# A change to a kernel

A Trainium2 kernel in raw Bass. Each change is traced through the code before it is run; then its result is given, and at the end why.

## The inputs

From the reference program:

~~~python
D_MODEL = 1024
BATCH = 1
SEQ = 128
DEPTH = 2
DEC_BATCH = 1
DEC_SEQ = 256
PAST_LEN = 128
GRID_W = 64
C_CONV = 256
CONV_W = 31
C_FNO = 256
FNO_GROUPS = 4
FNO_GW = C_FNO // FNO_GROUPS
N_HEADS = 8
HEAD_DIM = 64
C_RWKV = N_HEADS * HEAD_DIM
G_RANK = 128
W_RANK = 64
A_RANK = 64
N_DIR = 2
N_BRANCH = 3
D_FF = 2816
N_EXPERTS = 8
TOP_K = 2
D_FF_E = 1408
N_DENSE = (DEPTH + 1) // 2
N_MOE = DEPTH // 2
RMS_EPS = 1e-6
LN_EPS = 1e-5
GN_EPS = 64e-5
OFF_CONV = 0
OFF_FNO = OFF_CONV + 2 * C_CONV
OFF_RWKV = OFF_FNO + C_FNO
N_SHIFT = 3 * C_RWKV + G_RANK + N_DIR * (W_RANK + A_RANK)
OFF_GATE = OFF_RWKV + N_SHIFT
D_IN = OFF_GATE + N_BRANCH * D_MODEL
kernel_name = "hybrid_conv_fnet_rwkv7_diffusion_step"
~~~

The reference program's inputs, by name, type and shape:

~~~text
x_prompt: float32 [1, 128, 1024]
x_sample: float32 [1, 256, 1024]
state_rwkv: float32 [1, 2, 2, 8, 64, 64]
c: float32 [1, 1024]
c_ctx: float32 [1024]
norm1: float32 [2, 1024]
norm2: float32 [2, 1024]
w_ada: float32 [2, 1024, 6144]
b_ada: float32 [2, 6144]
w_in: float32 [2, 1024, 5760]
dw_w: float32 [2, 31, 256]
dw_b: float32 [2, 256]
conv_ln_g: float32 [2, 256]
conv_ln_b: float32 [2, 256]
w_conv_out: float32 [2, 256, 1024]
w_fno_out: float32 [2, 256, 1024]
shift_mu: float32 [2, 1920]
g_up: float32 [2, 128, 512]
dec_w0: float32 [2, 2, 512]
dec_up: float32 [2, 2, 64, 512]
iclr_a0: float32 [2, 2, 512]
iclr_up: float32 [2, 2, 64, 512]
k_k: float32 [2, 512]
k_a: float32 [2, 512]
r_k: float32 [2, 8, 64]
gn_g: float32 [2, 512]
gn_b: float32 [2, 512]
w_rwkv_out: float32 [2, 512, 1024]
w_o: float32 [2, 1024, 1024]
ffn_w_gate: float32 [1, 1024, 2816]
ffn_w_up: float32 [1, 1024, 2816]
ffn_w_down: float32 [1, 2816, 1024]
w_router: float32 [1, 1024, 8]
b_router: float32 [1, 8]
moe_w_gate: float32 [1, 8, 1024, 1408]
moe_w_up: float32 [1, 8, 1024, 1408]
moe_w_down: float32 [1, 8, 1408, 1024]
final_norm: float32 [1024]
~~~

## The kernel

This version passes the check below. Parts that the changes do not touch are left out, as marked.

~~~python
from contextlib import ExitStack
import numpy as np
import concourse.bass as bass
from concourse import mybir
P = 128
DM, DEPTH = 1024, 2
TP, TS = 128, 256
T = TP + TS
SEG = ((0, TP), (TP, T))
KD = DM // P
GRID, CONV_W = 64, 31
CC, CF, CR = 256, 256, 512
HD, NH = 64, 8
# ... lines 14 to 23 left out
NE, DE, KE = 8, 1408, 11
CHUNKS = ((0, 512), (512, 512), (1024, 384))
DOWN = ((0, 4), (4, 4), (8, 3))
GATHER_AT = (29, 32)
E_PIECES = [(which, 2 * k, 2, c0, n) for c0, n in CHUNKS for which in ("moe_w_gate", "moe_w_up") for k in range(KD // 2)]
E_PIECES += [("moe_w_down", k, 1, 0, DM) for k in range(KE - 1)]
# ... lines 30 to 35 stand in the diff
NJOB = 16
DECAY = float(np.exp(-0.5))
F32 = mybir.dt.float32
FILL = 4
F32R = mybir.dt.float32r
I32 = mybir.dt.int32
# ... lines 42 to 45 left out
def tables():
    i = np.arange(P)
    out = {}
    out["ident"] = np.eye(P)
    out["ones"] = np.ones((P, P))
    out["before"] = (i[:, None] < i[None, :]) * 1.0
    out["iota"] = np.tile(np.arange(P), (P, 1))
    out["code"] = np.tile(np.arange(24), (P, 1))
# ... lines 54 to 83 left out
    at, n = {}, 0
    for k, v in tables().items():
        at[k] = (n, v.shape[1])
        n += v.shape[1]
    return at, n
VEC = {
# ... lines 90 to 95 left out
R_CW, R_RK, R_CNT, R_SL, R_FL, R_PS, R_JL, R_TM = 180, 252, 276, 284, 356, 372, 388, 408
# ... lines 97 to 113 left out
def e_transposes(pe, s, transpose, psum, eprod, i, c):
    pe.wait_ge(s("e_prod"), i * 3 + 3 + c + 1)
    if c == 2:
        pe.wait_ge(s("e_pT_rest"), i * 3 + 1)
    k0, kn = DOWN[c]
    for k in range(kn):
        last = transpose(psum[6 + c % 2][:, k * P:(k + 1) * P], eprod[:, (k0 + k) * P:(k0 + k + 1) * P])
    last.then_inc(s("e_pT_full"), 1)
def e_turned(psum, parts_, c):
# ... lines 123 to 130 stand in the diff
def build(nc, dram, outs, marks):
    yp, ys, new_state = outs
    tcol, ncols = table_columns()
    with ExitStack() as ctx:
        TOTAL = 52992 - 80
        base = (nc.sbuf_base + 31) // 32 * 32
        ctx.enter_context(nc.sbuf_tensor("arena", [P, TOTAL], F32))
        psum = [ctx.enter_context(nc.psum_tensor(f"bank{i}", [P, 512], F32)) for i in range(8)]
        used = {}
        def cut(name, start, n):
            used[name] = (start, start + n)
            assert start + n <= TOTAL, (name, start + n)
            return nc.alloc_sbuf_tensor_at(name, [P, n], F32, offset=base + 4 * start, align_bytes=4)[:, :]
        def parts(name, w, k, *starts):
            return [nc.alloc_sbuf_tensor_at(f"{name}_{part}", [P, k * w], F32R, offset=base + 4 * start, align_bytes=4)[:, :]
# ... lines 146 to 160 left out
        hT = cut("hT", o, KD * T).rearrange("p (k t) -> p k t", k=KD); o += KD * T
        low_end = o
        second = cut("second", o, ncols - n_first); o += ncols - n_first
        RING, SLOT = 6, 4 * 256
# ... lines 165 to 176 left out
        BK = cut("BK", o, 2 * NM * T).rearrange("p (k m t) -> p k m t", k=2, m=NM)
# ... lines 178 to 214 left out
        at_ = lambda name: used[name][0]
        merged = [cut(f"merged{k}", at_("Tt") + (4 + k) * T if k < 4 else at_("kk") + (k - 4) * T, T) for k in range(KD)]
        h_parts = {
# ... lines 218 to 220 left out
            "merged": parts("merged", T, KD, at_("z"), at_("z") + KD * T),
            "prod": parts("prod", T, KF, at_("z"), ffn_at),
        }
        assert at_("z") + 2 * KD * T <= used["cvT"][1]
        NSLOT = 3
        w_parts = [parts(f"weights{i}", P, 4, at_("St") + 1024 * i, at_("St") + 1024 * i + 512) for i in range(NSLOT)]
        o = low_end
        htok = cut("htok", o, 3 * DM).rearrange("p (j d) -> p j d", j=3)
        hT_parts = parts("htoken", DM, 3, o, o + 3 * DM); o += 6 * DM
        hG = parts("hG", P, KD, o, o + DM); o += 2 * DM
        eprod = cut("eprod", o, DE); o += DE
        ey = [p_[:, 0, :] for p_ in parts("ey", DM, 1, o, o + DM)]; o += 2 * DM
        eprodT = parts("eprodT", P, KE, o, o + DE); o += 2 * DE
        sel, selT = parts("sel", P, 3, o, o + 3 * P); o += 6 * P
# ... lines 235 to 240 stand in the diff
        brt = cut("brt", o, 8); o += 8
        yacc = cut("yacc", used["hT"][0], 3 * DM).rearrange("p (j d) -> p j d", j=3)
        o = (o + 7) // 8 * 8
        e_raw = [cut(f"e_raw{i}", o + i * DM, DM) for i in range(E_RAW)]; o += E_RAW * DM
        e_w = [[p[:, 0, :] for p in parts(f"e_w{i}", DM, 1, o + 2 * i * DM, o + (2 * i + 1) * DM)] for i in range(E_PARTS)]
        assert o + 2 * E_PARTS * DM <= TOTAL
# ... lines 247 to 249 left out
        ident, ones, heads, before, iota = (tab(k) for k in ("ident", "ones", "heads", "before", "iota"))
# ... lines 251 to 275 left out
        def sem(name):
            if name not in sems:
                sems[name] = Sem(name)
            return sems[name]
        def at(name, *key):
            return sem(name).h, marks.get((name,) + key, 1)
        class Counts:
            def __init__(self, steps):
                self.steps = steps
            def up(self, name, *key, by=1):
                s = sem(name)
                s.n += by
                marks[(name,) + key] = s.n
                if by == 1:
                    self.last = (s.h, s.n)
                return s.h, by
            def step(self):
                return self.up(self.steps)
            def read(self, *job):
                name = f"bank_free{marks.get(('bank',) + job, 0)}"
                self.last = at(name, *job)
                return sem(name).h, 1
            def fill(self, *job):
                return self.up(f"bank_full{marks[('bank',) + job]}", *job)
            def latest(self):
                return self.last
        def bank(*job):
            return psum[marks.get(("bank",) + job, 0)]
        def filled(*job):
            return at(f"bank_full{marks.get(('bank',) + job, 0)}", *job)
        def drained(*job):
            return at(f"bank_free{marks.get(('bank',) + job, 0)}", *job)
# ... lines 308 to 372 left out
        def _(sp):
            S = Counts("sync_step")
            for n, (key, (src, k, w), last) in enumerate(blocks):
                if key[0] == "z" and key[2:] == (0, 0):
                    l = key[1]
                    if l > 0:
                        sp.wait_ge(*filled("gup", l - 1, 3))
                    for i, src_ in enumerate((dram["dec_up"][l].rearrange("d r c -> (d r) c"),
                                              dram["iclr_up"][l].rearrange("d r c -> (d r) c"), dram["g_up"][l])):
                        sp.dma_start(low[:, i, :], src_).then_inc(*S.up("low_in", l, by=16))
                if n >= RING:
                    prev = blocks[n - RING][2]
                    if blocks[n - RING][0] in last_piece:
                        sp.wait_ge(*at("rest_ready", *last_piece[blocks[n - RING][0]]))
                    elif prev[0] == "ada":
                        sp.wait_ge(*at("block_used", *prev))
                    else:
                        sp.wait_ge(*filled(*prev))
                dst = ring[n % RING][:, 0:k * w].rearrange("p (k n) -> p k n", k=k)
                sp.dma_start(dst, src).then_inc(*S.up(f"block_in{n % RING}", *key, by=16))
            sp.wait_ge(*at("h2_ready", 1))
            sp.wait_ge(*filled("o", 1, 7))
            sp.wait_ge(*at("out_stored", "state", 1, 1))
            def expert_weights(e, job):
                for n, (name, k0, kn, c0, w) in enumerate(E_PIECES):
                    if n >= E_RAW and job is None:
                        sp.wait_ge(sem("e_rest").h, n - E_RAW + 1)
                    elif n >= E_RAW:
                        sp.wait_ge(sem("e_rest").h, job * NPC + n - E_RAW + 1)
                    elif job is not None:
# ... lines 403 to 421 stand in the diff
                marks[(f"bank_free{b}",) + job] = uses[b]
                prev_job[b] = job
            def begin(*job, use=None):
                b = jobs[0] % 4 if use is None else use
                jobs[0] += use is None
                marks[("bank",) + job] = b
                if b in prev_job:
                    pe.wait_ge(*at(f"bank_free{b}", *prev_job[b]))
                used_for(b, *job)
                return psum[b]
            def transpose(out, src, n=P):
                return pe.transpose(out, src, ident[0:n, 0:n])
            def mm(out, lhsT, rhs, start, stop):
                return pe.matmul(out, lhsT, rhs, start=start, stop=stop)
# ... lines 436 to 441 left out
            def vectors(l):
# ... lines 443 to 446 left out
                last.then_inc(*E.fill("vec", l))
            vectors(0)
            pe.wait_ge(*at("x_in"))
            for k in range(KD):
# ... lines 451 to 453 left out
                last.then_inc(*E.fill("xt", k))
# ... lines 455 to 457 left out
            def norm_sum(l, which):
# ... lines 459 to 463 left out
                last.then_inc(*E.fill("norm", l, which))
# ... lines 465 to 476 left out
            def dense(job, phase, l, first=False):
# ... lines 478 to 489 left out
                last.then_inc(*E.fill(*job))
# ... lines 491 to 513 left out
            for l in range(DEPTH):
# ... lines 515 to 588 left out
                for d in range(2):
# ... lines 590 to 595 left out
                    for cp in range(NCP):
                        for i in range(3 if d == 0 else 2):
                            b = begin("tok", l, d, cp, i)
                            for m in range(NM):
                                src = (BK[:, i, m, :] if i < 2 else z[:, 8 + m, :])[:, cp * P:(cp + 1) * P]
# ... lines 601 to 711 left out
                    for cp in range(NCP):
# ... lines 713 to 727 left out
                        last.then_inc(*E.fill("Y", l, d, cp))
                    b = begin("sf", l, d)
                    pe.wait_ge(*drained("S", l, d, 1 - d))
                    for m in range(NM):
                        last = transpose(b[0:64, m * P:(m + 1) * P], Sfin[:, m, :])
                    last.then_inc(*E.fill("sf", l, d))
# ... lines 734 to 736 left out
                def gates(pos, src, kn):
                    b_ = BRANCHES[pos]
                    for m in range(KD):
# ... lines 740 to 743 left out
                        tile(b[:, 0:T], lambda k: wb(k, m % 2), lambda k: src[:, k, :], kn).then_inc(*E.fill("br", l, b_, m))
# ... lines 745 to 747 left out
                for m in range(2):
                    pe.wait_ge(*drained("fno2", l, m))
# ... lines 750 to 752 left out
                for cp in range(NCP):
# ... lines 754 to 758 left out
                    last.then_inc(*E.fill("yt", l, cp))
                for m in range(NM):
# ... lines 761 to 763 left out
                    mm(b[:, 0:T], heads, tmp4[1][:, m * T:(m + 1) * T], True, True).then_inc(*E.fill("bon", l, m))
                for m in range(NM):
                    b = begin("gup", l, m)
                    mm(b[:, 0:T], low[:, 2, m * P:(m + 1) * P], z[:, 12, :], True, True).then_inc(*E.fill("gup", l, m))
                for m in range(NM):
                    pe.wait_ge(*drained("gup", l, m))
# ... lines 770 to 775 left out
                if l % 2 == 0:
# ... lines 777 to 781 left out
                    for i in range(KF):
                        pe.wait_ge(*at("prod_rest", l, i))
                        for half in range(2):
                            key = ("fd", l, i, half)
                            pe.wait_ge(*at("rest_ready", *key))
                            for m in range(4):
                                last = three(psum[4 * half + m][:, 0:T], w_parts[piece_at[key] % NSLOT], h_parts["prod"], m, i, i == 0, i == KF - 1)
# ... lines 789 to 810 stand in the diff
                for i in range(j + 1):
                    mm(b[:, j * NE:(j + 1) * NE], before if i == j else ones, ch[:, i * NE:(i + 1) * NE], i == 0, i == j)
# ... lines 813 to 824 stand in the diff
                wr, wl = e_w[n % E_PARTS]
                for k in range(kn):
                    for c0 in range(0, w, 512):
                        cols_ = slice(k * w + c0, k * w + min(w, c0 + 512))
                        out, start, stop = k_out(k0 + k, c0)
                        out = out[:, 0:cols_.stop - cols_.start]
                        mm(out, x[0][:, k0 + k, :], wr[:, cols_], start, False)
                        mm(out, x[1][:, k0 + k, :], wr[:, cols_], False, False)
                        last = mm(out, x[0][:, k0 + k, :], wl[:, cols_], False, stop)
                last.then_inc(s("e_used"), 1)
            def gather(part):
                for k in range(KD):
                    b = psum[2 - 2 * part + k // 4]
# ... lines 838 to 841 left out
            def slots(i):
                for j in range(3):
                    transpose(psum[4][:, j * P:(j + 1) * P], sel[:, j, :].bitcast(F32))
                for j in range(3):
                    last = mm(psum[5][:, 0:1], sel[:, j, :].bitcast(F32), wsel[:, j:j + 1], j == 0, j == 2)
                last.then_inc(s("e_selT_full"), 1)
            def scatter(i, n_):
                j, half = divmod(n_, 2)
                if n_ == 0:
                    pe.wait_ge(s("e_ey"), i * 2 + 2)
                if n_ >= 2:
                    pe.wait_ge(s("e_sc_done"), i * 6 + n_ - 1)
                cols_ = slice(half * 512, (half + 1) * 512)
# ... lines 855 to 864 stand in the diff
                for c in range(3):
                    pe.wait_ge(s("e_prod"), i * 3 + 3 + (1 if c == 2 else 0))
                    if c == 1:
                        slots(i)
                    for n in range(c * CHUNK_PIECES, (c + 1) * CHUNK_PIECES):
                        which = int(E_PIECES[n][0] == "moe_w_up")
                        e_piece(i, n, hG, lambda k, c0: (psum[2 * (c % 2) + which], k == 0, k == KD - 1))
                        if 2 <= n < 8:
                            scatter(i, n - 2)
                    if c > 0:
                        e_transposes(pe, s, transpose, psum, eprod, i, c - 1)
                for n in range(3 * CHUNK_PIECES, NPC):
                    k0 = E_PIECES[n][1]
# ... lines 878 to 885 left out
                    if n == GATHER_AT[0]:
                        pe.wait_ge(s("e_sel"), i + 2)
# ... lines 888 to 895 left out
            for k in range(KD):
# ... lines 897 to 899 left out
                last.then_inc(*E.fill("ey", k))
            norm_sum(DEPTH, 0)
            pe.wait_ge(*at("h_ready", DEPTH))
            for j in range(3):
                for half in range(2):
# ... lines 905 to 907 left out
                    last.then_inc(*E.fill("yo", j, half))
        @block.scalar
        def _(act):
            E = Counts("act_step")
            a = act.activation
            act.dma_start(first, dram["tables"][:, 0:n_first]).then_inc(*E.up("first_in", by=16))
            def rows_in(l):
                for g in (2 * l, 2 * l + 1):
                    r = 0
                    for name, n in VEC["AB"[g % 2]] + (SHARED if g == 0 else ()):
                        src = dram[name] if r >= sum(n_ for _, n_ in VEC["AB"[g % 2]]) else dram[name][l]
                        act.dma_start(rows[r:r + n, g, :], flat(src).rearrange("(r c) -> r c", c=P))\
                            .then_inc(*E.up(f"rows_in{l}", by=16))
                        r += n
            rows_in(0)
            for j in range(3):
                src = dram["x_prompt"][0] if j == 0 else dram["x_sample"][0][(j - 1) * P:j * P, :]
                act.dma_start(xin[:, j, :], src).then_inc(*E.up("x_in", by=16))
            for l in range(1, DEPTH):
                rows_in(l)
            act.dma_start(second, dram["tables"][:, n_first:ncols]).then_inc(*E.up("second_in", by=16))
            def load_state(l):
                sti = st_in.rearrange("p (h k) -> p h k", h=NH)
                for d in range(2):
                    act.dma_start(sti[64 * d:64 * d + 64, :, :], dram["state_rwkv"][0, l, d].rearrange("h v k -> v h k"))\
                        .then_inc(*E.up("st_in", l, by=16))
# ... lines 934 to 972 left out
            def convert(n):
                key, block, raw, _ = pieces[n]
# ... lines 975 to 978 left out
                if n >= NSLOT:
                    prev, _, _, job = pieces[n - NSLOT]
# ... lines 981 to 1009 left out
            for l in range(DEPTH):
# ... lines 1011 to 1021 left out
                for m in range(6):
                    ahead("cf", l, m)
                    act.wait_ge(*filled("cf", l, m))
                    src = bank("cf", l, m)[:, 0:T]
# ... lines 1026 to 1072 left out
                for d in range(2):
# ... lines 1074 to 1077 left out
                    for cp in range(NCP):
                        for i in range(3 if d == 0 else 2):
                            act.wait_ge(*filled("tok", l, d, cp, i))
                            dst = tok[:, i, cp, :] if i < 2 else vtok[:, cp, :]
# ... lines 1082 to 1098 left out
                    for i, step in enumerate(steps(d)):
# ... lines 1100 to 1103 left out
                        a(Wb[i % 2][q, :], bank("W", l, d, i)[q, :], ACT.Copy).then_inc(*E.read("W", l, d, i))
                    if d == 0:
                        for cp in range(NCP):
                            act.wait_ge(*filled("Y", l, d, cp))
                            a(Y[:, cp, :], bank("Y", l, d, cp)[:, :], ACT.Copy).then_inc(*E.read("Y", l, d, cp))
# ... lines 1109 to 1112 left out
                    a(so, bank("sf", l, d)[0:64, :], ACT.Copy).then_inc(*E.read("sf", l, d))
                    act.wait_ge(*E.latest())
                    act.dma_start(new_state[0, l, d].rearrange("h v k -> v h k"), so.rearrange("p (h k) -> p h k", h=NH))\
                        .then_inc(*E.up("out_stored", "state", l, d, by=16))
# ... lines 1117 to 1121 left out
                for i in range(3 * KD):
# ... lines 1123 to 1127 left out
                    elif i >= 8:
                        act.wait_ge(*drained("br", l, BRANCHES[0], m))
                    a(gsig(i), bank("gate", l, b_, m)[:, 0:T], ACT.Sigmoid).then_inc(*E.read("gate", l, b_, m))
                    if i == 0:
                        act.wait_ge(*drained("cln", l, 0))
# ... lines 1133 to 1136 left out
                    if i == 3:
# ... lines 1138 to 1141 left out
                        a(cq[:, 0, :], bank("cln", l, 1)[:, 0:T], ACT.Sqrt, bias=eps[1e-5], scale=1.0 / CC)\
                            .then_inc(*E.read("cln", l, 1))
# ... lines 1144 to 1146 left out
                    if b_ == 2 and m == 1 and l + 1 < DEPTH:
                        for i in range(NM):
                            act.wait_ge(*drained("gup", l, i))
                        ada_copies(l + 1, (0,))
                    if b_ == 2 and m > 0:
                        act.wait_ge(*at("gated", l, 2, m - 1))
                        a(h_parts["merged"][0][:, m - 1, :], merged[m - 1], ACT.Copy).then_inc(*E.up("m_rounded", l, m - 1))
                act.wait_ge(*at("gated", l, 2, KD - 1))
                a(h_parts["merged"][0][:, KD - 1, :], merged[KD - 1], ACT.Copy).then_inc(*E.up("m_rounded", l, KD - 1))
# ... lines 1156 to 1163 left out
                if l % 2 == 0:
                    for m in range(KF + 1):
                        if m < KF:
                            ahead("fg", l, m)
                            act.wait_ge(*filled("fg", l, m))
                            if m >= 3:
                                act.wait_ge(*drained("fu", l, m - 3))
                            a(fsig[m % 3], bank("fg", l, m)[:, 0:T], ACT.Sigmoid).then_inc(*E.up("fsig_ready", l, m))
                            ahead("fu", l, m)
                        if m > 0:
                            act.wait_ge(*drained("fu", l, m - 1))
                            a(h_parts["prod"][0][:, m - 1, :], fprod[(m - 1) % 3], ACT.Copy)\
                                .then_inc(*E.up("prod_rounded", l, m - 1))
# ... lines 1177 to 1193 stand in the diff
                    a(hG[part][:, 4 * h:4 * h + 4, :], psum[2 - 2 * part + h][:, :].rearrange("p (k s) -> p k s", k=4), ACT.Copy)\
# ... lines 1195 to 1216 stand in the diff
                    a(esig[:, 0:n], psum[2 * (c % 2)][:, 0:n], ACT.Sigmoid).then_inc(s("e_sig"), 1)
                    if c == 0:
                        act.wait_ge(s("e_selT_full"), i + 1)
                        a(selT, psum[4][:, 0:3 * P].rearrange("p (j s) -> p j s", j=3), ACT.Copy).then_inc(s("e_selT"), 1)
# ... lines 1221 to 1233 stand in the diff
            squares(DEPTH, 0)
            root(DEPTH, 0)
            for j in range(3):
                for half in range(2):
                    act.wait_ge(*filled("yo", j, half))
                    a(htok[:, j, half * 512:(half + 1) * 512], bank("yo", j, half)[:, :], ACT.Copy)\
                        .then_inc(*E.read("yo", j, half))
                act.wait_ge(*E.latest())
                dst = yp[0] if j == 0 else ys[0][(j - 1) * P:j * P, :]
                act.dma_start(dst, htok[:, j, :]).then_inc(*E.up("out_stored", "y", j, by=16))
        @block.vector
        def _(dve):
            E = Counts("dve_step")
            tt, ts, stt = dve.tensor_tensor, dve.tensor_scalar, dve.scalar_tensor_tensor
            M, A, SUB = ALU.mult, ALU.add, ALU.subtract
# ... lines 1249 to 1253 left out
            def normed(l, which, scale=None):
                dve.wait_ge(*drained("norm", l, which))
                dve.reciprocal(rs, rs).then_inc(*E.step())
                dve.wait_ge(*E.latest())
                dst = hT if scale is None else sq
# ... lines 1259 to 1277 left out
            def residual(job, l, gate, which):
                for m in range(KD):
                    src = bank(*job(m)) if job(m)[0] != "fdown" else psum[m]
# ... lines 1281 to 1288 left out
                    if job(m)[0] == "fdown":
                        if m < 4:
                            ins.then_inc(sem(f"bank_free{m}").h, 1)
                        else:
                            ins.then_inc(*E.up("fdown_done", l))
                    else:
                        ins.then_inc(*E.read(*job(m)))
            def rest(phase, l, g, src):
                dve.wait_ge(*at("x_rounded", phase, l, g))
                xr, xl = (p[:, 2 * g:2 * g + 2, :] for p in h_parts[phase])
                tt(xl, src, xr.bitcast(F32), SUB).then_inc(*E.up("x_parts", phase, l, g))
# ... lines 1300 to 1323 left out
            for l in range(DEPTH):
# ... lines 1325 to 1370 left out
                def taps(n):
                    for i in range(done_taps[0], min(done_taps[0] + n, 2 * CONV_W)):
                        j, m = divmod(i, 2)
                        dst = cvT[:, m, :].rearrange("p (r t) -> p r t", t=GRID)
                        src, w = glu[:, m, :, j:j + GRID], v("dw_w", l, 2 * j + m)
# ... lines 1376 to 1435 left out
                for d in range(2):
# ... lines 1437 to 1440 left out
                    for cp in range(NCP):
                        for hp in range(NH // 2):
                            dve.wait_ge(*filled("pair", l, d, cp, hp))
                            src = bank("pair", l, d, cp, hp)[:, :].rearrange("p (h w) -> p h w", h=2)
# ... lines 1445 to 1454 left out
                    for lev in range(1, LEVELS):
                        for u in range(NCP):
                            dve.wait_ge(*filled("D", l, d, lev, u))
                            src = bank("D", l, d, lev, u)[:, :].rearrange("p (h w) -> p h w", h=NH)
# ... lines 1459 to 1468 left out
                    for i, step in enumerate(steps(d)):
# ... lines 1470 to 1474 left out
                        for c in sorted(step, key=lambda c: nxt(d, c) == "end"):
# ... lines 1476 to 1481 left out
                            for hh in range(2):
                                r = slice(64 * hh, 64 * hh + 64)
                                dst = Sfin[r, :, :] if n == "end" else St[r, n, :, r]
# ... lines 1485 to 1507 left out
                def gated(pos, m):
# ... lines 1509 to 1512 left out
                    dst = merged[m] if pos == 0 else g
# ... lines 1514 to 1529 left out
                dve.wait_ge(*drained('cln', l, 1))
# ... lines 1531 to 1555 left out
                for cp in range(NCP):
# ... lines 1557 to 1562 left out
                    ins.then_inc(*E.read("yt", l, cp))
                for m in range(NM):
                    dve.wait_ge(*filled("bon", l, m))
                    tt(tmp4[2][:, m * T:(m + 1) * T], bank("bon", l, m)[:, 0:T], z[:, 8 + m, :], M).then_inc(*E.read("bon", l, m))
                dve.wait_ge(*E.latest())
                tt(yT, yT, tmp4[2].rearrange("p (m t) -> p m t", m=NM), A).then_inc(*E.step())
                dve.wait_ge(*E.latest())
                for m in range(NM):
                    dve.wait_ge(*filled("gup", l, m))
                    tt(yT[:, m, :], yT[:, m, :], bank("gup", l, m)[:, 0:T], M).then_inc(*E.read("gup", l, m))
# ... lines 1573 to 1581 left out
                if l % 2 == 0:
                    for g in range(4):
                        rest("ffn", l, g, hT[:, 2 * g:2 * g + 2, :])
                    for m in range(KF):
                        dve.wait_ge(*at("fsig_ready", l, m))
                        dve.wait_ge(*filled("fg", l, m))
                        tt(fsig[m % 3], fsig[m % 3], bank("fg", l, m)[:, 0:T], M).then_inc(*E.read("fg", l, m))
                        dve.wait_ge(*E.latest())
                        dve.wait_ge(*filled("fu", l, m))
                        if m >= 3:
                            dve.wait_ge(*at("prod_rest", l, m - 3))
                        tt(fprod[m % 3], fsig[m % 3], bank("fu", l, m)[:, 0:T], M).then_inc(*E.read("fu", l, m))
                        if m > 0:
                            rest_prod(l, m - 1)
# ... lines 1596 to 1603 stand in the diff
            dve.wait_ge(*E.latest())
            for j in range(3):
                dve.max_index(rt[:, R_IX + 8 * j:R_IX + 8 * j + 8].bitcast(U32), rt[:, R_MX + 8 * j:R_MX + 8 * j + 8],
                                     lg[:, 8 * j:8 * j + 8]).then_inc(*E.step())
            mx = rt[:, R_MX:R_MX + 24].rearrange("p (j e) -> p j e", j=3)
            tt(rt[:, R_D:R_D + 3], mx[:, :, 0], mx[:, :, 1], SUB).then_inc(*E.step())
            dve.wait_ge(*E.latest())
            dve.tensor_copy(rt[:, R_IF:R_IF + 24], rt[:, R_IX:R_IX + 24].bitcast(U32)).then_inc(*E.step())
            dve.wait_ge(*E.latest())
            code8 = tab("code")[:, 0:NE]
            for j in range(3):
                for i in range(2):
                    ts(rt[:, R_OH + 24 * i + 8 * j:R_OH + 24 * i + 8 * j + 8], code8,
# ... lines 1617 to 1626 stand in the diff
                o_ = rt[:, R_OH + 8 * j:R_OH + 8 * j + 8]
                ts(o_, o_, rt[:, R_P + j:R_P + j + 1], None, M).then_inc(*E.step())
            dve.wait_ge(*E.latest())
            for j in range(3):
                for t in range(3):
                    stt(rt[:, R_CW + 24 * j + 8 * t:R_CW + 24 * j + 8 * t + 8],
                               rt[:, R_OH + 24 + 8 * j:R_OH + 24 + 8 * j + 8], rt[:, R_P + 3 + j:R_P + 4 + j],
                               rt[:, R_OH + 8 * j:R_OH + 8 * j + 8], M, A).then_inc(*E.step())
            dve.wait_ge(*filled("rank"))
            rk = rt[:, R_RK:R_RK + 24]
            stt(rk, bank("rank")[:, 0:24], 1.0, rt[:, 0:24], A, M).then_inc(*E.step())
            cnt = rt[:, R_CNT:R_CNT + 8]
            dve.tensor_copy(cnt, bank("rank")[:, 24:32]).then_inc(*E.read("rank"))
            dve.wait_ge(*E.latest())
            for j in range(3):
# ... lines 1642 to 1647 stand in the diff
            dve.wait_ge(*E.latest())
            dve.tensor_tensor_scan(rt[:, R_PS:R_PS + 16], ones[:, 0:16], fl, 0.0, M, A).then_inc(*E.step())
            dve.wait_ge(*E.latest())
            tt(rt[:, R_PS:R_PS + 16], rt[:, R_PS:R_PS + 16], fl, M).then_inc(*E.step())
            jl = rt[:, R_JL:R_JL + 17]
            dve.wait_ge(*E.latest())
            dve.tensor_reduce(jl[:, 0:1], rt[:, R_PS:R_PS + 16], AX.X, ALU.max).then_inc(*E.step())
            dve.wait_ge(*E.latest())
            ts(jl[:, 0:1], jl[:, 0:1], float(NE), None, A).then_inc(*E.step())
            dve.tensor_copy(jl[:, 1:9], code8).then_inc(*E.step())
            for q in range(8):
                o_ = rt[:, R_TM + 16 * q:R_TM + 16 * q + 16]
                stt(o_, rt[:, R_PS:R_PS + 16], float(q + 1), tab("code")[:, 8:24], ALU.is_equal, M).then_inc(*E.step())
            dve.wait_ge(*E.latest())
            dve.tensor_reduce(jl[:, 9:17], rt[:, R_TM:R_TM + 128].rearrange("p (q i) -> p q i", q=8), AX.X, A).then_inc(*E.step())
            dve.wait_ge(*E.latest())
            t1 = rt[:, R_TM:R_TM + 17]
            ts(t1, jl, float(NE), -float(NE), ALU.is_ge, M).then_inc(*E.step())
            ts(rt[:, R_TM + 32:R_TM + 49], jl, float(2 * NE), -float(NE), ALU.is_ge, M).then_inc(*E.step())
            dve.wait_ge(*E.latest())
            tt(t1, t1, rt[:, R_TM + 32:R_TM + 49], A).then_inc(*E.step())
            dve.wait_ge(*E.latest())
            tt(t1, t1, jl, A).then_inc(*E.step())
            dve.wait_ge(*E.latest())
# ... lines 1672 to 1692 stand in the diff
                dst = yacc[:, j, half * 512:(half + 1) * 512]
                tt(dst, dst, psum[6 + half][:, :], A).then_inc(s("e_sc_done"), 1)
            def output_rest(i):
                for half in range(2):
# ... lines 1697 to 1721 stand in the diff
                    dve.wait_ge(s("e_silu"), i * 3 + c + 1)
                    tt(eprod[:, c0:c0 + n], esig[:, 0:n], psum[2 * (c % 2) + 1][:, 0:n], M).then_inc(s("e_prod"), 1)
                    if c > 0:
# ... lines 1725 to 1734 stand in the diff
            dve.tensor_copy(stat[:, 84:85], ident[:, 0:1]).then_inc(*E.up("yacc_ready"))
            residual(lambda m: ("ey", m), 1, 40, 2)
            normed(DEPTH, 0, lambda k: v("final_norm", 0, k))
        @block.gpsimd
        def _(pool):
            E = Counts("pool_step")
            def rests(*kinds):
                for n in phase_pieces(*kinds):
                    key, _, raw, _ = pieces[n]
# ... lines 1744 to 1746 left out
            for l in range(DEPTH):
                rests(("z", l), ("cf", l))
                pool.wait_ge(*filled("cf", l, 5))
                pool.memset(St, 0.0).then_inc(*E.up("St_zero", l))
                for d in range(2):
                    pool.wait_ge(*filled("pair", l, d, NCP - 1, NH // 2 - 1))
                    for u in range(NCP):
                        pool.tensor_copy(Tt[:, u, :, :], tab("eye64").rearrange("p (a w) -> p a w", a=1).broadcast_to([P, NH, C]))\
                            .then_inc(*E.up("Tt_eye", l, d, u))
# ... lines 1756 to 1761 stand in the diff
        "ffn_w_gate", "ffn_w_up", "ffn_w_down", "w_router", "b_router",
        "moe_w_gate", "moe_w_up", "moe_w_down", "final_norm"]
_OUTS = [(1, TP, DM), (1, TS, DM), (1, DEPTH, 2, NH, HD, HD)]
def kernel(**inputs):
    import concourse.bacc as bacc
    from concourse.bass_utils import run_bass_kernel_spmd as run
# ... lines 1768 to 1770 left out
    for _ in range(2):
        nc = bacc.Bacc("TRN2", target_bir_lowering=False, num_devices=1)
        dram = {n: nc.dram_tensor(f"in_{n}", a.shape, F32, kind="ExternalInput").ap() for n, a in arrays.items()}
        outs = [nc.dram_tensor(f"out_{i}", s, F32, kind="ExternalOutput").ap() for i, s in enumerate(_OUTS)]
        build(nc, dram, outs, marks)
    r = run(nc, [{f"in_{n}": a for n, a in arrays.items()}], core_ids=[0])
    return tuple(r.results[0][f"out_{i}"] for i in range(len(_OUTS)))
~~~

## The check

Each version is built for the chip and then run in the instruction-level simulator with its race detector on. The run must end, and the outputs must be finite and agree with the reference within bounds. A version can fail by a data race, a semaphore race, a deadlock, NaN or inf, wrong values, a read of memory that it has not written, or a refusal by the build. The simulator fills memory that was never written with NaN and refuses most reads of bytes that still belong to an earlier tile.

## Change 1, to the kernel above

~~~diff
--- before.py
+++ after.py
@@ -30,6 +30,7 @@
 E_PIECES += [("moe_w_down", KE - 1, 1, h * DM // 2, DM // 2) for h in range(2)]
 NPC = len(E_PIECES)
 E_RAW, E_PARTS = NPC // 2, 4
+E_AHEAD = E_PARTS - 1
 assert NPC % E_RAW == 0 and NPC % E_PARTS == 0
 CHUNK_PIECES = KD
 NCODE = 3 * NE
@@ -123,8 +124,10 @@
     k0, kn = DOWN[c]
     src = psum[6 + c % 2][:, 0:kn * P].rearrange("p (k s) -> p k s", k=kn)
     return (src,) + tuple(p[:, k0:k0 + kn, :] for p in parts_)
+def e_landed(n):
+    return f"e_first{n}" if n < E_AHEAD else f"e_in{n % E_RAW}"
 def e_rest(eng, s, e_raw, e_w, i, n):
-    _, _, kn, _, w = E_PIECES[n]
+    _, _, kn, _, w = E_PIECES[n % NPC]
     eng.wait_ge(s("e_rounded"), i * NPC + n + 1)
     wr, wl = (p[:, 0:kn * w] for p in e_w[n % E_PARTS])
     eng.tensor_tensor(wl, e_raw[n % E_RAW][:, 0:kn * w], wr.bitcast(F32), ALU.subtract).then_inc(s("e_rest"), 1)
@@ -235,6 +238,7 @@
         wsel = cut("wsel", o, 3); o += 3
         wslot = cut("wslot", o, 1); o += 1
         esig = cut("esig", o, 512); o += 512
+        lgT = cut("lgT", used["esig"][0], T)
         rt = cut("rt", o, 900); o += 900
         rt_i = rt[:, 560:600].bitcast(I32)
         wrt = cut("wrt", o, 64).rearrange("p (k e) -> p k e", k=KD); o += 64
@@ -403,19 +407,21 @@
                         sp.wait_ge(sem("e_rest").h, (job - 1) * NPC + n - E_RAW + NPC + 1)
                     src = dram[name][0, e].rearrange("(k p) n -> p k n", p=P)[:, k0:k0 + kn, c0:c0 + w]
                     dst = e_raw[n % E_RAW][:, 0:kn * w].rearrange("p (k n) -> p k n", k=kn)
-                    sp.dma_start(dst, src).then_inc(sem(f"e_in{n % E_RAW}").h, 16)
+                    sp.dma_start(dst, src).then_inc(sem(e_landed(n)).h, 16)
             expert_weights(0, None)
             sp.wait_ge(*at("jobs_ready"))
             jobs = sp.value_load(rt_i[0:1, 0:1], min_val=NE, max_val=NJOB)
             with sp.Fori(1, jobs) as j:
                 e = sp.value_load(rt_i[0:1, bass.ds(j + 1, 1)], min_val=0, max_val=NE - 1)
                 expert_weights(e, j)
+            for n in range(E_AHEAD):
+                sp.sem_inc(sem(e_landed(n)).h, 16)
             sp.wait_ge(sem("out_stored").h, 16 * 7)
         @block.tensor
         def _(pe):
             E = Counts("pe_step")
             jobs = [0]
-            uses = [0] * 4
+            uses = [0] * 8
             prev_job = {}
             def used_for(b, *job):
                 uses[b] += 1
@@ -789,22 +795,30 @@
                             last.then_inc(*E.up("piece_used", *key))
                     for m in range(4):
                         used_for(m, "fdown", l, m)
-            b = begin("logit")
+            b = begin("logit", use=6)
             pe.wait_ge(*at("h2_ready", DEPTH - 1))
             pe.wait_ge(*at("h_odd", DEPTH - 1, 1, 3))
             pe.wait_ge(*at("router_in"))
+            for k in range(KD):
+                last = mm(b[0:NE, 0:T], wrt[:, k, :], hT[:, k, :], k == 0, k == KD - 1)
+            last.then_inc(*E.fill("logit"))
+            def turn_tokens(ks):
+                for k in ks:
+                    b = begin("htok", k, use=None if k < 4 else k)
+                    for i in range(4):
+                        j, kk_ = divmod(4 * k + i, KD)
+                        last = transpose(b[:, i * P:(i + 1) * P], hT[:, kk_, j * P:(j + 1) * P])
+                    last.then_inc(*E.fill("htok", k))
+            def warm(n):
+                for _ in range(n * FILL):
+                    mm(psum[7][:, 0:P], ident, ident, True, True)
+            turn_tokens(range(1))
+            b = begin("logit_turned", use=6)
             for j in range(3):
-                for k in range(KD):
-                    mm(b[:, j * NE:(j + 1) * NE], hT[:, k, j * P:(j + 1) * P], wrt[:, k, :], k == 0, False)
-                last = mm(b[:, j * NE:(j + 1) * NE], ones[0:1, :], brt[0:1, :], False, True)
-            last.then_inc(*E.fill("logit"))
-            for k in range(6):
-                b = begin("htok", k)
-                for i in range(4):
-                    j, kk_ = divmod(4 * k + i, KD)
-                    last = transpose(b[:, i * P:(i + 1) * P], hT[:, kk_, j * P:(j + 1) * P])
-                last.then_inc(*E.fill("htok", k))
-            b = begin("rank")
+                last = pe.transpose(b[:, j * NE:(j + 1) * NE], lgT[0:NE, j * P:(j + 1) * P], ident[0:NE, 0:NE])
+            last.then_inc(*E.fill("logit_turned"))
+            turn_tokens(range(1, 3))
+            b = begin("rank", use=6)
             pe.wait_ge(*at("chosen_ready"))
             ch = rt[:, 0:24]
             for j in range(3):
@@ -813,12 +827,13 @@
             for i in range(3):
                 last = mm(b[:, 24:32], ones, ch[:, i * NE:(i + 1) * NE], i == 0, i == 2)
             last.then_inc(*E.fill("rank"))
-            pe.wait_ge(*at("jobs_ready"))
+            turn_tokens(range(3, 6))
             for m in range(4):
                 pe.wait_ge(*at(f"bank_free{m}", *prev_job[m]))
             pe.wait_ge(*at("fdown_done", 0))
             s = lambda name: sem(name).h
             pe.sem_inc(s("e_used"), E_PARTS)
+            warm(2)
             def e_piece(i, n, x, k_out):
                 _, k0, kn, _, w = E_PIECES[n]
                 pe.wait_ge(s("e_rest"), i * NPC + n + 1)
@@ -855,10 +870,13 @@
                 mm(psum[6 + half][:, :], selT[:, j, :], ey[0][:, cols_], True, False)
                 mm(psum[6 + half][:, :], selT[:, j, :], ey[1][:, cols_], False, True).then_inc(s("e_sc"), 1)
             for k in range(6):
-                pe.wait_ge(*drained("htok", k))
+                pe.wait_ge(*at("htok_rounded", k))
             pe.wait_ge(s("e_sel"), 1)
             gather(0)
+            for k in range(6):
+                pe.wait_ge(*drained("htok", k))
             gather(1)
+            pe.wait_ge(*at("jobs_ready"))
             njobs = pe.value_load(rt_i[0:1, 0:1], min_val=NE, max_val=NJOB)
             with pe.Fori(0, njobs) as i:
                 pe.wait_ge(s("e_hG"), i * 4 + 4)
@@ -1177,17 +1195,31 @@
                     for n in phase_pieces(("fd", l)):
                         convert(n)
             act.dma_start(wrt, dram["w_router"][0].rearrange("(k p) e -> p k e", p=P)).then_inc(*E.up("router_in", by=16))
-            act.dma_start(brt[0:1, :], dram["b_router"]).then_inc(*E.up("router_in", by=16))
+            act.dma_start(brt[0:NE, 0:1], dram["b_router"].rearrange("o e -> e o")).then_inc(*E.up("router_in", by=16))
+            def round_tokens(ks):
+                for k in ks:
+                    act.wait_ge(*filled("htok", k))
+                    flatk = hT_parts[0].rearrange("p j d -> p (j d)")[:, k * 512:(k + 1) * 512]
+                    a(flatk, bank("htok", k)[:, :], ACT.Copy).then_inc(*E.up("htok_rounded", k))
+            round_tokens(range(3))
             act.wait_ge(*at("chosen_ready"))
             for i in range(2):
                 a(rt[:, R_P + 3 * i:R_P + 3 * i + 3], rt[:, R_D:R_D + 3], ACT.Sigmoid, scale=1.0 if i == 0 else -1.0)\
                     .then_inc(*E.up("weights_ready", i))
-            for k in range(6):
-                act.wait_ge(*filled("htok", k))
-                flatk = hT_parts[0].rearrange("p j d -> p (j d)")[:, k * 512:(k + 1) * 512]
-                a(flatk, bank("htok", k)[:, :], ACT.Copy).then_inc(*E.up("htok_rounded", k))
+            round_tokens(range(3, 6))
             s = lambda name: sem(name).h
-            act.wait_ge(*at("jobs_ready"))
+            def e_round(i, n0, n1):
+                for n in range(n0, n1):
+                    _, _, kn, _, w = E_PIECES[n % NPC]
+                    act.wait_ge(s("e_used"), i * NPC + n + 1)
+                    if n % NPC < E_AHEAD:
+                        act.wait_ge(s(e_landed(n % NPC)), i * 16 + 16 * (n // NPC + 1))
+                    elif n % E_RAW < E_AHEAD:
+                        act.wait_ge(s(e_landed(n)), i * 16 + 16)
+                    else:
+                        act.wait_ge(s(e_landed(n)), i * (16 * NPC // E_RAW) + 16 * (n // E_RAW + 1))
+                    a(e_w[n % E_PARTS][0][:, 0:kn * w], e_raw[n % E_RAW][:, 0:kn * w], ACT.Copy).then_inc(s("e_rounded"), 1)
+            e_round(0, 0, E_AHEAD)
             def e_gathered(i, part):
                 for h in range(2):
                     act.wait_ge(s("e_gather"), i * 4 + 2 * part + h + 1)
@@ -1195,22 +1227,16 @@
                         .then_inc(s("e_hG"), 1)
             e_gathered(0, 0)
             e_gathered(0, 1)
+            act.wait_ge(*at("jobs_ready"))
             njobs = act.value_load(rt_i[0:1, 0:1], min_val=NE, max_val=NJOB)
             with act.Fori(0, njobs) as i:
-                def e_round(n0, n1):
-                    for n in range(n0, n1):
-                        _, _, kn, _, w = E_PIECES[n]
-                        act.wait_ge(s("e_used"), i * NPC + n + 1)
-                        act.wait_ge(s(f"e_in{n % E_RAW}"), i * (16 * NPC // E_RAW) + 16 * (n // E_RAW + 1))
-                        a(e_w[n % E_PARTS][0][:, 0:kn * w], e_raw[n % E_RAW][:, 0:kn * w], ACT.Copy).then_inc(s("e_rounded"), 1)
                 def e_turn(c):
                     act.wait_ge(s("e_pT_full"), i * 3 + c + 1)
                     src, dst, _ = e_turned(psum, eprodT, c)
                     a(dst, src, ACT.Copy).then_inc(s("e_pT"), 1)
-                e_round(0, E_PARTS)
-                done = E_PARTS
+                done = E_AHEAD
                 for c, (c0, n) in enumerate(CHUNKS):
-                    e_round(done, CHUNK_PIECES * (c + 1) + E_PARTS - 1)
+                    e_round(i, done, CHUNK_PIECES * (c + 1) + E_PARTS - 1)
                     done = CHUNK_PIECES * (c + 1) + E_PARTS - 1
                     act.wait_ge(s("e_used"), i * NPC + E_PARTS + CHUNK_PIECES * (c + 1))
                     act.wait_ge(s("e_prod"), i * 3 + 3 + c)
@@ -1221,13 +1247,13 @@
                         a(wslot, psum[5][:, 0:1], ACT.Copy).then_inc(s("e_selT"), 1)
                     else:
                         e_turn(c - 1)
-                e_round(done, done + 4)
+                e_round(i, done, done + 4)
                 e_turn(2)
-                e_round(done + 4, GATHER_AT[0] + E_PARTS)
+                e_round(i, done + 4, GATHER_AT[0] + E_PARTS)
                 e_gathered(i + 1, 0)
-                e_round(GATHER_AT[0] + E_PARTS, GATHER_AT[1] + 3)
+                e_round(i, GATHER_AT[0] + E_PARTS, GATHER_AT[1] + E_PARTS)
                 e_gathered(i + 1, 1)
-                e_round(GATHER_AT[1] + 3, NPC)
+                e_round(i, GATHER_AT[1] + E_PARTS, NPC + E_AHEAD)
                 act.wait_ge(s("e_used"), i * NPC + E_PARTS + NPC)
                 for half in range(2):
                     a(ey[0][:, half * 512:(half + 1) * 512], psum[4 + half][:, :], ACT.Copy, scale=wslot).then_inc(s("e_eyr"), 1)
@@ -1596,8 +1622,10 @@
                     rest_prod(l, KF - 1)
                     residual(lambda m: ("fdown", l, m), l, 40, 2)
             dve.wait_ge(*filled("logit"))
+            ts(lgT[0:NE, :], bank("logit")[0:NE, 0:T], brt[0:NE, 0:1], None, A).then_inc(*E.read("logit"))
+            dve.wait_ge(*filled("logit_turned"))
             lg = rt[:, R_LG:R_LG + 24]
-            dve.tensor_copy(lg, bank("logit")[:, 0:24]).then_inc(*E.read("logit"))
+            dve.tensor_copy(lg, bank("logit_turned")[:, 0:24]).then_inc(*E.read("logit_turned"))
             dve.wait_ge(*E.latest())
             for j in range(3):
                 dve.max(rt[:, R_MX + 8 * j:R_MX + 8 * j + 8], lg[:, 8 * j:8 * j + 8]).then_inc(*E.step())
@@ -1617,10 +1645,6 @@
                               rt[:, R_IF + 8 * j + i:R_IF + 8 * j + i + 1], None, ALU.is_equal).then_inc(*E.step())
             dve.wait_ge(*E.latest())
             tt(rt[:, 0:24], rt[:, R_OH:R_OH + 24], rt[:, R_OH + 24:R_OH + 48], A).then_inc(*E.up("chosen_ready"))
-            for k in range(6):
-                dve.wait_ge(*at("htok_rounded", k))
-                hi, lo = (p_.rearrange("p j d -> p (j d)")[:, k * 512:(k + 1) * 512] for p_ in hT_parts)
-                tt(lo, bank("htok", k)[:, :], hi.bitcast(F32), SUB).then_inc(*E.read("htok", k))
             for i in range(2):
                 dve.wait_ge(*at("weights_ready", i))
             for j in range(3):
@@ -1642,6 +1666,19 @@
                 for t in range(3):
                     ts(rt[:, R_SL + 24 * j + 8 * t:R_SL + 24 * j + 8 * t + 8], rk[:, 8 * j:8 * j + 8],
                               -1.0 - P * t, None, A).then_inc(*E.step())
+            s = lambda name: sem(name).h
+            def select(code):
+                for j in range(3):
+                    ts(sel[:, j, :], iota, rt[:, code(R_SL + 24 * j)], None, ALU.is_equal)
+                for j in range(3):
+                    ins = dve.tensor_copy(wsel[:, j:j + 1], rt[:, code(R_CW + 24 * j)])
+                return ins
+            dve.wait_ge(*E.latest())
+            select(lambda at_: slice(at_, at_ + 1)).then_inc(s("e_sel"), 1)
+            for k in range(6):
+                dve.wait_ge(*at("htok_rounded", k))
+                hi, lo = (p_.rearrange("p j d -> p (j d)")[:, k * 512:(k + 1) * 512] for p_ in hT_parts)
+                tt(lo, bank("htok", k)[:, :], hi.bitcast(F32), SUB).then_inc(*E.read("htok", k))
             fl = rt[:, R_FL:R_FL + 16]
             for t in range(2):
                 ts(fl[:, 8 * t:8 * t + 8], cnt, float(P * (t + 1)), None, ALU.is_gt).then_inc(*E.step())
@@ -1672,21 +1709,11 @@
             dve.tensor_copy(rt_i[:, 1:17], t1[:, 1:17]).then_inc(*E.step())
             dve.tensor_copy(rt_i[:, 0:1], jl[:, 0:1]).then_inc(*E.step())
             dve.tensor_copy(rt_i[:, 17:34], jl).then_inc(*E.up("jobs_ready"))
-            s = lambda name: sem(name).h
-            dve.memset(yacc, 0.0).then_inc(*E.step())
-            for zero in (ey[0], ey[1], selT):
-                dve.memset(zero.bitcast(F32), 0.0).then_inc(*E.step())
-            dve.memset(wslot, 0.0).then_inc(*E.step())
-            dve.wait_ge(*E.latest())
+            dve.wait_ge(*at("zeroed", "yacc"))
+            dve.wait_ge(*at("zeroed", "wslot"))
             dve.sem_inc(s("e_prod"), 3)
             dve.sem_inc(s("e_eyr"), 2)
             njobs = dve.value_load(rt_i[0:1, 0:1], min_val=NE, max_val=NJOB)
-            def select(code):
-                for j in range(3):
-                    ts(sel[:, j, :], iota, rt[:, bass.ds(code + (R_SL + 24 * j), 1)], None, ALU.is_equal)
-                for j in range(3):
-                    ins = dve.tensor_copy(wsel[:, j:j + 1], rt[:, bass.ds(code + (R_CW + 24 * j), 1)])
-                return ins
             def add_output(i, n_):
                 j, half = divmod(n_, 2)
                 dve.wait_ge(s("e_sc"), i * 6 + n_ + 1)
@@ -1697,25 +1724,24 @@
                     dve.wait_ge(s("e_eyr"), i * 2 + half + 1)
                     cols_ = slice(half * 512, (half + 1) * 512)
                     stt(ey[1][:, cols_], psum[4 + half][:, :], wslot, ey[0][:, cols_].bitcast(F32), M, SUB).then_inc(s("e_ey"), 1)
-            select(dve.value_load(rt_i[0:1, 18:19], min_val=0, max_val=NCODE - 1)).then_inc(s("e_sel"), 1)
+            def e_rests(i, n0, n1):
+                for n in range(n0, n1):
+                    e_rest(dve, s, e_raw, e_w, i, n)
+            e_rests(0, 0, E_AHEAD)
             with dve.Fori(0, njobs) as i:
-                def e_rests(n0, n1):
-                    for n in range(n0, n1):
-                        e_rest(dve, s, e_raw, e_w, i, n)
                 def e_turn_rest(c):
                     dve.wait_ge(s("e_pT"), i * 3 + c + 1)
                     src, rounded_, dst = e_turned(psum, eprodT, c)
                     tt(dst, src, rounded_.bitcast(F32), SUB).then_inc(s("e_pT_rest"), 1)
-                done = E_PARTS - 1
-                e_rests(0, done)
+                done = E_AHEAD
                 output_rest(i)
                 for c, (c0, n) in enumerate(CHUNKS):
                     if c == 0:
                         for n_ in range(6):
-                            e_rests(done, 5 + n_)
+                            e_rests(i, done, 5 + n_)
                             done = 5 + n_
                             add_output(i, n_)
-                    e_rests(done, CHUNK_PIECES * (c + 1) + E_PARTS - 1)
+                    e_rests(i, done, CHUNK_PIECES * (c + 1) + E_PARTS - 1)
                     done = CHUNK_PIECES * (c + 1) + E_PARTS - 1
                     dve.wait_ge(s("e_sig"), i * 3 + c + 1)
                     tt(esig[:, 0:n], esig[:, 0:n], psum[2 * (c % 2)][:, 0:n], M).then_inc(s("e_silu"), 1)
@@ -1725,10 +1751,11 @@
                         e_turn_rest(c - 1)
                     if c == 1:
                         dve.wait_ge(s("e_selT_full"), i + 1)
-                        select(dve.value_load(rt_i[0:1, bass.ds(i + 19, 1)], min_val=0, max_val=NCODE - 1)).then_inc(s("e_sel"), 1)
-                e_rests(done, done + 4)
+                        code = dve.value_load(rt_i[0:1, bass.ds(i + 19, 1)], min_val=0, max_val=NCODE - 1)
+                        select(lambda at_: bass.ds(code + at_, 1)).then_inc(s("e_sel"), 1)
+                e_rests(i, done, done + 4)
                 e_turn_rest(2)
-                e_rests(done + 4, NPC)
+                e_rests(i, done + 4, NPC + E_AHEAD)
             output_rest(njobs)
             for n_ in range(6):
                 add_output(njobs, n_)
@@ -1756,6 +1783,13 @@
                 rests(("gate", l), ("o", l))
                 if l % 2 == 0:
                     rests(("fg", l), ("fu", l), ("fd", l))
+            pool.wait_ge(*filled("o", DEPTH - 1, KD - 1))
+            for zero in (ey[0], ey[1], selT):
+                pool.memset(zero.bitcast(F32), 0.0).then_inc(*E.step())
+            pool.memset(wslot, 0.0).then_inc(*E.up("zeroed", "wslot"))
+            for k in range(6):
+                pool.wait_ge(*filled("htok", k))
+            pool.memset(yacc, 0.0).then_inc(*E.up("zeroed", "yacc"))
 _INS = ["x_prompt", "x_sample", "state_rwkv", "c", "c_ctx", "norm1", "norm2", "w_ada", "b_ada", "w_in",
         "dw_w", "dw_b", "conv_ln_g", "conv_ln_b", "w_conv_out", "w_fno_out", "shift_mu", "g_up",
         "dec_w0", "dec_up", "iclr_a0", "iclr_up", "k_k", "k_a", "r_k", "gn_g", "gn_b", "w_rwkv_out", "w_o",
~~~

### Trace

1. Hunks in order.
- E_AHEAD = 3; `e_landed` splits semaphores into `e_first0..2` and `e_in*`; `e_rest` indexes pieces modulo NPC.
- `lgT` aliases `esig`.
- SP: DMAs increment `e_landed(n)`, and three `sem_inc` of 16 follow the loop. `uses` grows to 8.
- PE: logits transposed into bank 6 as [8, 384], then turned back; the token transposes are split; htok 4 and 5 use banks 4 and 5; `rank` uses bank 6; `warm(2)` writes bank 7; the `jobs_ready` wait moves later.
- PE: gather(0) waits on `htok_rounded`, gather(1) on drained.
- ACT: bias load to `brt[0:8, 0:1]`, split rounding, `e_round` hoisted with three pieces ahead.
- DVE: bias add into lgT, early `select`, later htok rests, memsets and one wait removed, `e_rests` hoisted.
- Pool: memsets of ey, selT, wslot, yacc.

2. Piece counts. E_PIECES is 24 + 10 + 2 = 36, so NPC = 36, E_RAW = 18, E_PARTS = 4. Pieces 0..2 add 16 per job to `e_first`; pieces 18..20 add 16 per job to `e_in0..2`; the others share `e_in3..17` at 32 per job. Do the ACT waits match? Job 0, n=0: 16. n=36 in iteration i: i*16 + 32, the next job's landing. n=18: i*16 + 16. n=21: i*32 + 32. All match. In the last iteration n=36 wants 16*(njobs+1), which SP's trailing `sp.sem_inc` supplies.

3. Can that trailing increment meet a wait meant for a DMA? SP leaves the last job only after its wait at n=35, e_rest >= job*36 + 18. Piece 0 of that job had been rounded by then, so its `e_first0` increments had arrived. The order is closed by the `e_rest` waits.

4. The phantom pieces. n=36 uses e_w[0] and e_raw[0], which holds piece 18 of the last job, already awaited by ACT, with 1024 columns written earlier by piece 0. The read is of initialised bytes, and the result is never multiplied. e_rounded and e_rest each start at 3 and gain 36 per iteration, in step with `i * NPC + n + 1`.

5. Does the loop lock? n=38 needs piece 34; PE piece 34 needs rounding 34, done earlier, and DVE's `e_rest` of it. No cycle. In the prologue, ACT n=0 needs e_used from PE, which needs htok 0..3 drained by DVE, which needs only ACT's rounding, placed before. No cycle.

6. Logit path. mm output b[0:8, 0:384] from lhsT wrt [128, 8] and rhs hT [128, 384]: 384 fp32 columns fit one bank. DVE `ts(lgT[0:NE, :], ... brt[0:NE, 0:1] ...)` reads one PSUM tensor and a per-partition scalar, which is legal. PE reads lgT after `begin("logit_turned", use=6)`, whose wait on bank_free6 is the increment of that same ts. The bias DMA is covered by router_in before the matmul that the ts waits for. `rank` waits for the logit_turned copy in the same way.

7. Banks 4..7. Layer 0's fdown read banks 4..7 on DVE before h2_ready of layer 1, which PE awaits before bank 6, so htok in 4 and 5 and `warm` in 7 follow. Htok 0..3 occupy four rotating banks. output_rest(0) reads banks 4 and 5, full of finite transposes, times wslot zero; slots(0) writes bank 4 only after scatter's e_ey wait.

8. Early select. It uses code 0, the value jl[1] = code8[0] that the old value_load fetched. R_CW and R_SL are complete at the added `dve.wait_ge(*E.latest())`. Its sel is published by e_sel before gather(0). htok_rounded covers the rounded half, drained the other.

9. Pool memsets. yacc shares hT; it waits for all six htok fills, after which PE has read hT, the logits included. ey, selT and wslot wait only for the fill of o 1,7, while layer 1's second norm still runs. Whether its `sq` buffer lies under ey depends on lines 178 to 214, left out, so nothing is claimed. Their completion reaches DVE through `zeroed`, Pool's later memset; each Q7 core is in order, so the wslot increment covers them.

10. The removed DVE block. Old order: tensor_copy to rt_i, four kinds of memset with step increments, `dve.wait_ge(*E.latest())`, then value_load. That wait stood on the last memset, issued behind the rt_i copies, so it covered them too. New order:
`dve.tensor_copy(rt_i[:, 0:1], jl[:, 0:1]).then_inc(*E.step())`
`dve.tensor_copy(rt_i[:, 17:34], jl).then_inc(*E.up("jobs_ready"))`
`dve.wait_ge(*at("zeroed", "yacc"))`, the wslot wait, two `sem_inc`, then
`njobs = dve.value_load(rt_i[0:1, 0:1], ...)`.
Does any wait here stand for DVE's own copies? `zeroed` reaches 2 from Pool, whose chain is filled o and filled htok 0..5, all reached before jobs_ready. PE's htok transposes depend on chosen_ready at most. So Pool's increments may be long past, and both waits fall through.

11. Is queue order enough? The Trainium skill's VectorE page ("The DRAIN you can't avoid") says a same-engine read-after-write is unsafe without a semaphore. The PSUM page separates sequencer work from engine instructions: earlier ones are only dispatched, not complete. value_load fills a register from bytes that the DVE datapath is still writing. PE, ACT and SP all await jobs_ready before the same load; DVE alone does not. The file puts a latest wait before many dependent DVE reads elsewhere. The semaphore increments on e_prod and e_eyr do not wait either. Nothing orders the write of rt_i[0] with this read.

12. Consequence: the loop bound may be stale on DVE, giving a wrong job count or a hang, but the race is met first, on every run. The later in-loop value_load at c == 1 comes long after and is a lesser access of the same kind.

13. Weighing. Semaphore totals, banks and the logit path close. The unseen layout leaves a possible overlap for Pool's early memsets. The certain fault is the lost completion wait between the rt_i copies and DVE's own value_load, an unordered write and read of SBUF. The forecast is that the race detector stops this version there. Some doubt remains about how the detector treats a register load on the writing engine.

Verdict before the run: it fails with a data race (chance of passing: 23 in 100).

### Result

The version failed with a data race.

~~~text
RaceCondition: Single-core race (core 0)
READ(rt_160) without proper synchronization with prior op WRITE(rt_160) which is DVE instruction #1053, but this READ is only synchronized with DVE instructions through #1051.
Prior Instruction I-16690 : DVE TensorCopy out=[dt.int32@rt_160_set+560:[[900, 128], [1, 1]]] in=[dt.float32@rt_160_set+388:[[900, 128], [1, 1]]]  update:S[dve_step]++1
Current Instruction I-16697 : DVE TensorLoad out=[R[DVE_tmp_load_rt_160_16696]] in=[dt.int32@rt_160_set+560:[[900, 1], [1, 1]]] 
~~~

## Trying a fix

Steps 10 and 11 found this fault. WRITE #1053 is the DVE TensorCopy into rt_i[:, 0:1] (rt_160_set+560), and the READ is DVE's own TensorLoad I-16697, synchronized only through #1051. DVE has to await jobs_ready, whose third copy follows both rt_i copies, before value_load.

~~~diff
--- before.py
+++ after.py
@@ -1710,4 +1710,5 @@
             dve.tensor_copy(rt_i[:, 0:1], jl[:, 0:1]).then_inc(*E.step())
             dve.tensor_copy(rt_i[:, 17:34], jl).then_inc(*E.up("jobs_ready"))
+            dve.wait_ge(*E.latest())
             dve.wait_ge(*at("zeroed", "yacc"))
             dve.wait_ge(*at("zeroed", "wslot"))
~~~

E.latest() names the jobs_ready increment of the third copy, so the wait covers all three rt_i copies, including the codes that the value_load at c == 1 reads. It adds no cycle, because those copies wait for nothing later. The risk lies in what the first message hid: the loop with its pieces rounded ahead. Its counts close on paper, and Pool's early memsets probably ran before the reported read without a complaint. Chance of passing: 84 in 100.

The patched version passed the check.

The pass bears out the missing completion wait; the patched version was not run on a chip. The patch cures the fault and keeps every part of the change: `dve.wait_ge(*E.latest())` holds DVE only for its own last copy, where `value_load` needs it. No other printed place needs the same wait. Both `zeroed` waits already stood before `value_load` in the failing version, so Pool's memsets had ended before the reported read. The pass proves no hunk alone.

## Why change 1 failed

The deciding rule is that a same-engine read after a write, with no explicit drain between them, needs a completion wait. The Trainium skill's VectorE page gives it, and the message reports the breach. Before the change, `dve.wait_ge(*E.latest())` stood on the last of five memsets, issued after the `rt_i` copies, and so covered them too. On a chip DVE could likely load a stale loop bound; not run.

The trace in hindsight. The forecast was right, by the real cause. Steps 10 and 11 decided it.

Step 12 is false in calling the in-loop load "a lesser access of the same kind": `dve.wait_ge(s("e_selT_full"), i + 1)` precedes it, and PE raises that semaphore only after its own `jobs_ready` wait.

Step 5 is false in "needs only ACT's rounding": DVE's htok block also follows waits on `weights_ready` and `filled("rank")`. Both are supplied earlier, so its conclusion stands.

Step 9 left the overlap of Pool's early memsets to left-out lines. The patched version's pass settles that for the simulator. The closing doubt about how the detector treats a register load is settled by the failing run's message, which reports the TensorLoad as the racing read.

To carry over. When work moves off an engine together with its closing wait, list every earlier write on that engine which the wait also covered, and check that each later access to those bytes, register loads included, is still ordered after the write's completion, by a wait of its own, by an explicit drain or through another engine's wait.
